# A change to a kernel

A Trainium2 kernel in Tile for eight cores. Each change is traced through the code before it is run; then its result is given, and at the end why.

## The inputs

From the reference program:

~~~python
D_MODEL = 1024
BATCH = 1
SEQ = 256
DEPTH = 1
CHUNK = 64
Q_BLOCK = 128
EPS = 1e-6
N_HEADS = 16
N_KV_HEADS = 4
HEAD_DIM = 64
ROPE_DIM = HEAD_DIM // 4
ROPE_THETA = 500000.0
IDX_HEADS = 8
IDX_DIM = 64
TOPK_MAX = 256
SSD_D_INNER = 2 * D_MODEL
SSD_HEAD_DIM = 64
SSD_HEADS = SSD_D_INNER // SSD_HEAD_DIM
SSD_GROUPS = 4
SSD_STATE = 128
SSD_CONV = 4
SSD_XBC = SSD_D_INNER + 2 * SSD_GROUPS * SSD_STATE
N_EXPERT_GROUPS = 4
EXPERTS_PER_GROUP = 8
EXPERT_TOPK = 2
EXPERT_HIDDEN = 256
Q_W = N_HEADS * HEAD_DIM
KV_W = N_KV_HEADS * HEAD_DIM
IQ_W = IDX_HEADS * IDX_DIM
SPLITS = (Q_W, KV_W, KV_W, IQ_W, IDX_DIM, IDX_HEADS, SSD_D_INNER, SSD_XBC, SSD_HEADS, D_MODEL, D_MODEL)
IN_PROJ_W = sum(SPLITS)
kernel_name = "hybrid_dsa_ssd_hiermoe_block"
~~~

The reference program's inputs, by name, type and shape, before any split over the cores:

~~~text
x: bfloat16 [1, 256, 1024]
attn_norm: bfloat16 [1, 1024]
w_in: bfloat16 [1, 1024, 9320]
q_norm: bfloat16 [1, 64]
k_norm: bfloat16 [1, 64]
idx_k_norm: bfloat16 [1, 64]
conv_w: bfloat16 [1, 4, 3072]
conv_b: bfloat16 [1, 3072]
dt_bias: bfloat16 [1, 32]
a_log: bfloat16 [1, 32]
d_skip: bfloat16 [1, 32]
ssd_norm: bfloat16 [1, 2048]
w_attn_branch: bfloat16 [1, 1024, 1024]
w_ssd_branch: bfloat16 [1, 2048, 1024]
w_out: bfloat16 [1, 1024, 1024]
ffn_norm: bfloat16 [1, 1024]
w_route_group: bfloat16 [1, 1024, 4]
b_route_group: bfloat16 [1, 4]
w_route_expert: bfloat16 [1, 1024, 32]
b_route_expert: bfloat16 [1, 32]
w_gate: bfloat16 [1, 4, 8, 1024, 256]
w_up: bfloat16 [1, 4, 8, 1024, 256]
w_down: bfloat16 [1, 4, 8, 256, 1024]
~~~

## The kernel

This version passes the check below. Parts that the changes do not touch are left out, as marked.

~~~python
import numpy as np
import concourse.bass as bass
from concourse import mybir
from concourse.kernels.custom_comms import mesh
F32 = mybir.dt.float32
BF = mybir.dt.bfloat16
ACT = mybir.ActivationFunctionType
ALU = mybir.AluOpType
AX = mybir.AxisListType
G = [list(range(8))]
C8 = ("core_a", "core_b", "hbm")
NEG = -1.0e30
EPS = 1e-6
# ... lines 14 to 21 left out
def _tables():
    half = 8
    inv = np.float32(500000.0) ** (-np.arange(half, dtype=np.float32) * np.float32(2.0) / np.float32(16))
    ang = np.arange(256, dtype=np.float32)[:, None] * inv[None, :].astype(np.float32)
    c, s = np.cos(ang.astype(np.float64)), np.sin(ang.astype(np.float64))
    cos = np.ones((128, 256)); sin = np.zeros((128, 256)); perm = np.zeros((128, 128))
    for b in (0, 64):
        for d in range(8):
            cos[b + d] = c[:, d]; cos[b + 8 + d] = c[:, d]
            sin[b + d] = -s[:, d]; sin[b + 8 + d] = s[:, d]
            perm[b + d, b + 8 + d] = 1; perm[b + 8 + d, b + d] = 1
    i = np.arange(128)
    ident = np.eye(128)
# ... lines 35 to 65 stand in the diff
        S.preload_act_table_set("natural_log_exp_and_others")
        xt = st("xt", [128, 2, 1024], BF, tag="xt")
# ... lines 68 to 120 stand in the diff
        w_z = wload("w_z", pid * 256 + 2120, 256)
        w_g = st("w_g", [128, 8, 2, 128], BF)
        Q.dma_start(out=w_g[:, :, 0, :], in_=wi[:, :, bass.ds(pid * 128 + 7272, 128)])
        Q.dma_start(out=w_g[:, :, 1, :], in_=wi[:, :, bass.ds(pid * 128 + 8296, 128)])
        wa = st("wa", [128, 8, 128], BF)
        Q.dma_start(out=wa[:], in_=ins["w_attn_branch"][0].rearrange("(k p) n -> p k n", p=128))
        ws = st("ws", [128, 16, 128], BF)
        Q.dma_start(out=ws[:], in_=ins["w_ssd_branch"][0].rearrange("(k p) n -> p k n", p=128))
        wo = st("wo", [128, 8, 1024], BF)
        Q.dma_start(out=wo[:], in_=ins["w_out"][0].rearrange("(k p) n -> p k n", p=128))
        wrb = st("wrb", [128, 8, 36], BF)
        Q.dma_start(out=wrb[:, :, 0:4], in_=ins["w_route_group"][0].rearrange("(k p) n -> p k n", p=128))
        Q.dma_start(out=wrb[:, :, 4:36], in_=ins["w_route_expert"][0].rearrange("(k p) n -> p k n", p=128))
        wg, wu, wd = [], [], []
        for e in range(4):
            for lst, nm in ((wg, "w_gate"), (wu, "w_up")):
                w = st(f"{nm}{e}", [128, 8, 256], BF)
                Q.dma_start(out=w[:], in_=ins[nm][0, 0, e].rearrange("(k p) n -> p k n", p=128))
                lst.append(w)
        wdA = st("wdA", [128, 4, 2, 1024], BF, tag="wA")
        for e in range(4):
            Q.dma_start(out=wdA[:, e], in_=ins["w_down"][0, 0, e].rearrange("(k p) n -> p k n", p=128))
            wd.append(wdA[:, e])
        o = 0
        def tb(n):
# ... lines 146 to 168 stand in the diff
        for kk in range(2):
            tp = ps("tp", BF)
# ... lines 171 to 177 stand in the diff
                S.activation(xhl[:, k, 0, :], src, ACT.Copy, scale=gA[:, k:k + 1])
                V.scalar_tensor_tensor(xhl[:, k, 1, :], src, gA[:, k:k + 1], xhl[:, k, 0, :], op0=ALU.mult, op1=ALU.subtract)
        op_ = ps("op_", BF)
        for k in range(8):
            T.transpose(op_[:, k * 32:(k + 1) * 32], xo[:, k * 128:(k + 1) * 128], identb[0:32, 0:32])
        V.tensor_copy(xoT[:].rearrange("p k q -> p (k q)"), op_[:, 0:256])
        xog = tm("xog", [128, 8, 32])
        V.tensor_tensor(xog[:], xoT[:], gA[:].unsqueeze(2).to_broadcast([128, 8, 32]), ALU.mult)
        V.tensor_copy(xohl[:, :, 0, :], xog[:])
        V.tensor_tensor(xohl[:, :, 1, :], xog[:], xohl[:, :, 0, :], ALU.subtract)
        ss = st("ss", [128, 2])
        junk = st("junk", [128, 1024], BF)
        for t in range(2):
            S.activation(junk[:], xt[:, t, :], ACT.Square, accum_out=ss[:, t:t + 1])
# ... lines 192 to 239 stand in the diff
            t1 = tm(nm + "t1", [128, w])
            P.tensor_tensor(t1[:], n, c, ALU.mult)
            t2 = tm(nm + "t2", [128, w])
            V.tensor_tensor(t2[:], pp_[:, 0:w], s_, ALU.mult)
# ... lines 244 to 250 stand in the diff
                for hl in range(2):
                    T.matmul(iqp[:, j * 32:(j + 1) * 32], lhsT=w_i[:, k, j * 128:(j + 1) * 128], rhs=xohl[:, k, hl, :], start=(k == 0 and hl == 0), stop=(k == 7 and hl == 1))
        xo4 = st("xo4", [128, 8, 2, 128], BF)
        for j in range(4):
            P.tensor_copy(xo4[:, :, :, j * 32:(j + 1) * 32], xohl[:])
        iwp = ps("iwp")
# ... lines 257 to 263 stand in the diff
        for a in range(2):
            P.tensor_copy(cs4[:, a, :].rearrange("p (j q) -> p j q", j=4), cso[:, a, :].unsqueeze(1).to_broadcast([128, 4, 32]))
        iqT = rope("iq", iqs[:], cs4[:, 0, :], cs4[:, 1, :], 128)
        iws = st("iws", [128, 2])
        iwj = st("iwj", [128, 8])
        for a, mk in enumerate((mske, msko)):
            V.scalar_tensor_tensor(iwj[:], iwp[:, 0:8], 1.0, mk, op0=ALU.mult, op1=ALU.mult, accum_out=iws[:, a:a + 1])
        wdg = st("wdg", [128, 2, 32])
        rel = st("rel", [128, 2, 256])
        for a in range(2):
            V.tensor_scalar(wdg[:, a, :], sel, iws[:, a:a + 1], None, op0=ALU.mult)
            sp = ps("sp")
            T.matmul(sp[:, 0:256], lhsT=iqT[a * 64:(a + 1) * 64, :], rhs=ikT[a * 64:(a + 1) * 64, :], start=True, stop=True)
            S.activation(rel[:, a, :], sp[:, 0:256], ACT.Relu)
        scp = ps("scp")
        for a in range(2):
            T.matmul(scp[0:32, 0:256], lhsT=wdg[:, a, :], rhs=rel[:, a, :], start=a == 0, stop=a == 1)
        wk = st("wk", [32, 256])
        V.tensor_tensor(wk[:], scp[0:32, 0:256], adm[:], ALU.add)
        m8 = st("m8", [32, 8])
        for _ in range(8):
            V.max(m8[:], wk[:])
            V.match_replace(wk[:], m8[:], wk[:], -3.0e38)
# ... lines 287 to 306 stand in the diff
        hvf = st("hvf", [128, 3, 4])
# ... lines 308 to 315 stand in the diff
        S.activation(dab[:], dab[:], ACT.Exp)
        S.activation(dab[:], dab[:], ACT.Ln, bias=1.0)
        Aab = st("Aab", [128, 4])
        S.activation(Aab[:], hvf[:, 1, :], ACT.Exp)
        dtv = st("dtv", [128, 2, 4])
        V.scalar_tensor_tensor(dtv[:], dtb[:], 0.0, dab[:], op0=ALU.max, op1=ALU.add)
        dtA = st("dtA", [128, 2, 4])
        V.scalar_tensor_tensor(dtA[:], dtv[:], -1.0, Aab[:].unsqueeze(1).to_broadcast([128, 2, 4]), op0=ALU.mult, op1=ALU.mult)
# ... lines 324 to 327 left out
        P.memset(xc[:, :, 0:3], 0.0)
        sc = st("sc", [128, 4, 256], tag="xt")
        lhs = [lambda k: w_x[:, k, 0:128], lambda k: w_x[:, k, 128:256], lambda k: w_B[:, k, :], lambda k: w_C[:, k, :]]
        for i in (2, 3, 0, 1):
            p_ = projT("xp", lhs[i])
            V.tensor_tensor(xc[:, i, 3:259], p_[:, 0:256], RS[:], ALU.mult)
            acc = tm(f"acc{i}", [128, 256])
            S.activation(acc[:], xc[:, i, 0:256], ACT.Identity, scale=cwv[:, 4 * i:4 * i + 1], bias=cbv[:, i:i + 1])
            for j in range(1, 4):
                V.scalar_tensor_tensor(acc[:], xc[:, i, j:j + 256], cwv[:, 4 * i + j:4 * i + j + 1], acc[:], op0=ALU.mult, op1=ALU.add)
            th = tm(f"th{i}", [128, 256])
            S.activation(th[:], acc[:], ACT.Tanh, scale=0.5)
            V.scalar_tensor_tensor(sc[:, i, :], th[:], 1.0, acc[:], op0=ALU.add, op1=ALU.mult)
        Gs = st("Gs", [128, 384])
        gp = ps("gp")
        T.matmul(gp[:, 0:256], lhsT=sc[:, 2, 0:128], rhs=sc[:, 3, :], start=True, stop=True)
        gp2 = ps("gp2")
        T.matmul(gp2[:, 0:128], lhsT=sc[:, 2, 128:256], rhs=sc[:, 3, 128:256], start=True, stop=True)
        S.activation(Gs[:, 0:256], gp[:, 0:256], ACT.Copy, scale=0.25)
# ... lines 347 to 365 stand in the diff
            V.tensor_tensor(zz[:], zp[:, 0:256], RS[:], ALU.mult)
            zt = tm(f"zt{i}", [128, 256])
            S.activation(zt[:], zz[:], ACT.Tanh, scale=0.5)
            V.scalar_tensor_tensor(zs[:, i, :], zt[:], 1.0, zz[:], op0=ALU.add, op1=ALU.mult)
# ... lines 370 to 397 stand in the diff
                T.matmul(oo[:, 128:256], lhsT=Xd[:, 1, h * 64:(h + 1) * 64], rhs=dec[:, 256:384], start=False, stop=True)
            ya_ = tm(f"ya{i}", [128, 256])
            V.scalar_tensor_tensor(ya_[:], sc[:, i, :], Dc[:, i:i + 1], yp[:, 0:256], op0=ALU.mult, op1=ALU.add)
            V.tensor_tensor(ya_[:], ya_[:], zs[:, i, :], ALU.mult)
            S.activation(ysq[:, i, :], ya_[:], ACT.Square)
            S.activation(yS[:, i, 0, :], ya_[:], ACT.Copy, scale=gS[:, i:i + 1])
            V.scalar_tensor_tensor(yS[:, i, 1, :], ya_[:], gS[:, i:i + 1], yS[:, i, 0, :], op0=ALU.mult, op1=ALU.subtract)
# ... lines 405 to 454 stand in the diff
        V.tensor_scalar(Rg[:], Rg[:], 0.5, None, op0=ALU.mult)
        mg = st("mg", [128, 8, 2, 2, 16], BF)
        mgp = []
        for t in range(2):
            sl = slice(t * 128, (t + 1) * 128)
            sg = ps("sg")
            for g in range(4):
                n_ = 0
                for R in (2 * g, 2 * g + 1):
                    for i in range(2):
                        for hl in range(2):
                            T.matmul(sg[:, g * 128:(g + 1) * 128], lhsT=YS[:, R, i, hl, sl], rhs=ws[:, 2 * R + i, :], start=n_ == 0, stop=n_ == 7)
                            n_ += 1
            m1 = tm(f"m1{t}", [128, 128])
            V.tensor_scalar(m1[:], sg[:, 0:128], Rg[:, t, 0:1], None, op0=ALU.mult)
            for g in range(1, 4):
                V.scalar_tensor_tensor(m1[:], sg[:, g * 128:(g + 1) * 128], Rg[:, t, g:g + 1], m1[:], op0=ALU.mult, op1=ALU.add)
            V.scalar_tensor_tensor(m1[:], gts[:, t, 128:256], 1.0, m1[:], op0=ALU.add, op1=ALU.mult)
            mgp.append(m1)
        for t in range(2):
            sl = slice(t * 128, (t + 1) * 128)
            pa = ps("pa")
            for R in range(8):
                for hl in range(2):
                    T.matmul(pa[:, 0:128], lhsT=YA[:, R, hl, sl], rhs=wa[:, R, :], start=(R == 0 and hl == 0), stop=(R == 7 and hl == 1))
            m2 = tm(f"m2{t}", [128, 128])
            V.scalar_tensor_tensor(m2[:], gts[:, t, 0:128], 1.0, pa[:, 0:128], op0=ALU.add, op1=ALU.mult)
            V.tensor_tensor(m2[:], m2[:], mgp[t][:], ALU.add)
            tp2 = ps("tp2")
            T.transpose(tp2[:, 0:128], m2[:], ident)
            src = tp2[:, 0:128].rearrange("p (s q) -> p s q", s=8)
            S.activation(mg[:, :, 0, t, :], src, ACT.Copy)
            V.tensor_tensor(mg[:, :, 1, t, :], src, mg[:, :, 0, t, :], ALU.subtract)
        MG = st("MG", [128, 8, 64], BF)
        mesh.tile_mesh_alltoall_device(tc, MG[:], mg[:].rearrange("p s a b q -> p s (a b q)"), "R p S f -> S p R f", replica_groups=G)
        xp1 = ps("xp1")
        for d in range(8):
            for R in range(8):
                T.matmul(xp1[:, d * 64:(d + 1) * 64], lhsT=wo[:, R, d * 128:(d + 1) * 128], rhs=MG[:, R, :], start=R == 0, stop=R == 7)
        x1 = st("x1", [128, 8, 32])
        xv = xp1[:].rearrange("p (d a q) -> p d a q", d=8, a=2)
        V.scalar_tensor_tensor(x1[:], xv[:, :, 0, :], 0.5, xoT[:], op0=ALU.mult, op1=ALU.add)
        V.scalar_tensor_tensor(x1[:], xv[:, :, 1, :], 0.5, x1[:], op0=ALU.mult, op1=ALU.add)
        sq1 = tm("sq1", [128, 8, 32])
        S.activation(sq1[:], x1[:], ACT.Square)
# ... lines 500 to 525 stand in the diff
        ge = st("ge", [32, 4])
        S.activation(ge[:], lg[:, 0:4], ACT.Exp, bias=gm[:, 1:2], accum_out=gm[:, 2:3])
        goh = st("goh", [32, 4])
        V.tensor_scalar(goh[:], lg[:, 0:4], gm[:, 0:1], NEG, op0=ALU.is_lt, op1=ALU.mult)
        el = st("el", [32, 32])
        V.tensor_tensor(el[:].rearrange("p (g e) -> p g e", g=4), lg[:, 4:36].rearrange("p (g e) -> p g e", g=4), goh[:].unsqueeze(2).to_broadcast([32, 4, 8]), ALU.add)
# ... lines 532 to 535 left out
        S.activation(nv[:, 1:2], t8[:, 1:2], ACT.Exp, bias=nv[:, 0:1])
        V.tensor_scalar(nv[:, 1:2], nv[:, 1:2], 1.0, gm[:, 2:3], op0=ALU.add, op1=ALU.mult)
        V.reciprocal(nv[:, 2:3], nv[:, 1:2])
        V.tensor_scalar(nv[:, 2:3], nv[:, 2:3], 0.5, None, op0=ALU.mult)
        ex = st("ex", [32, 32])
        S.activation(ex[:], el[:], ACT.Exp, bias=nv[:, 0:1])
        cm = st("cm", [32, 32])
        V.scalar_tensor_tensor(cm[:], el[:], t8[:, 1:2], ex[:], op0=ALU.is_ge, op1=ALU.mult)
# ... lines 544 to 556 stand in the diff
            for f in range(2):
                fs = slice(f * 128, (f + 1) * 128)
                ap_ = ps("ap_")
                for k in range(8):
                    T.matmul(ap_[:, 0:256], lhsT=wg[e][:, k, fs], rhs=HT[:, :, k * 32:(k + 1) * 32], start=k == 0, stop=k == 7)
                up_ = ps("up_")
                for k in range(8):
                    T.matmul(up_[:, 0:256], lhsT=wu[e][:, k, fs], rhs=HT[:, :, k * 32:(k + 1) * 32], start=k == 0, stop=k == 7)
                th = tm(f"eth{e}{f}", [128, 256])
                S.activation(th[:], ap_[:, 0:256], ACT.Tanh, scale=0.5)
                V.scalar_tensor_tensor(th[:], th[:], 1.0, ap_[:, 0:256], op0=ALU.add, op1=ALU.mult)
                V.tensor_tensor(th[:], th[:], up_[:, 0:256], ALU.mult)
                a = st(f"act{e}{f}", [128, 256], BF)
                P.tensor_tensor(a[:].rearrange("p (r q) -> p r q", r=8), th[:].rearrange("p (r q) -> p r q", r=8), CB[:, :, e, :], ALU.mult)
                acts.append(a)
        po = st("po", [128, 8, 8, 32], BF, tag="w_x")
        for d in range(8):
            dp = ps("dp")
# ... lines 575 to 577 left out
            src = dp[:, 0:256].rearrange("p (s q) -> p s q", s=8)
            if d % 2:
                S.activation(dst, src, ACT.Copy)
            else:
                V.tensor_copy(dst, src)
        PO = st("PO", [128, 8, 256], BF, tag="w_z")
# ... lines 584 to 590 stand in the diff
        for i in range(2):
            ft = ps("ft")
            for d4 in range(4):
                T.transpose(ft[0:32, d4 * 128:(d4 + 1) * 128], fin[:, i * 4 + d4, :], ident)
            if i:
                S.activation(fo[:, i * 512:(i + 1) * 512], ft[0:32, :], ACT.Copy)
            else:
                V.tensor_copy(fo[:, 0:512], ft[0:32, :])
        FO = st("FO", [32, 8, 1024], BF, tag="big")
        mesh.tile_mesh_allgather_device(tc, FO[:], fo[:], "R p f -> S p R f", replica_groups=G)
# ... lines 601 to 604 stand in the diff
~~~

## The check

Each version is built for the chip and then run in the instruction-level simulator with its race detector on. The run must end, and the outputs must be finite and agree with the reference within bounds. A version can fail by a data race, a semaphore race, a deadlock, NaN or inf, wrong values, a read of memory that it has not written, or a refusal by the build. The simulator fills memory that was never written with NaN and refuses most reads of bytes that still belong to an earlier tile. Tile gives a tile its slot at its first write; tiles of one tag take their slots in the order in which the code first writes them, while other ready work may be reordered; a deadlock over slots is found when the kernel is built.

## Change 1, to the kernel above

~~~diff
--- before.py
+++ after.py
@@ -35,31 +35,43 @@
     tri = (i[:, None] <= i[None, :]) * 1.0
     negm = np.where(i[None, :] < i[:, None], NEG, 0.0)
     blk = ((i[:, None] // 64) == (i[None, :] // 64)) / 64.0
+    sel3 = np.zeros((128, 4, 128))
+    for h in range(4):
+        for j in range(3):
+            sel3[32 * j + h, h, :] = 1
+    u0 = np.concatenate([tri, np.ones((128, 128)), np.ones((128, 128))], 1)
+    c16 = np.zeros((128, 2, 16)); s16 = np.zeros((128, 2, 16))
+    for t in range(2):
+        c16[:, t, 0:8] = c[t * 128:(t + 1) * 128]; c16[:, t, 8:16] = c16[:, t, 0:8]
+        s16[:, t, 0:8] = -s[t * 128:(t + 1) * 128]; s16[:, t, 8:16] = s[t * 128:(t + 1) * 128]
     sel = ((i[:, None] % 32) == np.arange(32)[None, :]) * 1.0
     mske = (np.arange(8)[None, :] == 2 * (i[:, None] // 32)) * 1.0
     msko = (np.arange(8)[None, :] == 2 * (i[:, None] // 32) + 1) * 1.0
-    tab = np.concatenate([ident, perm, blk, cos, sin, tri, negm, sel, mske, msko], 1).astype(np.float32)
+    tab = np.concatenate([ident, perm, c16.reshape(128, 32), s16.reshape(128, 32), u0, sel, mske, msko], 1).astype(np.float32)
+    tabb = np.concatenate([ident, negm, negm, sel3.reshape(128, 512)], 1)
     r = np.arange(256)
     adm = np.where((r[None, :] // 64) <= (r[:, None] // 64), 0.0, NEG).astype(np.float32)
-    return tab, adm, np.concatenate([cos, sin], 1).astype(np.float32)
+    return tab, adm, np.concatenate([cos, sin], 1).astype(np.float32), tabb
 def kernel(tc, ins, outs):
     nc = tc.nc
     V, S, P, T, Q = nc.vector, nc.scalar, nc.gpsimd, nc.tensor, nc.sync
     out = outs[0][0]
-    tab_np, adm_np, cs_np = _tables()
+    import ml_dtypes
+    tab_np, adm_np, cs_np, tabb_np = _tables()
     tab_d = nc.inline_tensor(tab_np, name="k_tab")
     adm_d = nc.inline_tensor(adm_np, name="k_adm")
     cs_d = nc.inline_tensor(cs_np, name="k_cs")
+    tabb_d = nc.inline_tensor(tabb_np.astype(ml_dtypes.bfloat16), name="k_tabb")
     pid = Q.partition_id()
     grp = pid // 2
+    pidp = P.partition_id()
+    grpp = pidp // 2
     with tc.sbuf_pool(name="sb", bufs=1) as sb, tc.sbuf_pool(name="sp_", bufs=12) as sp_, tc.sbuf_pool(name="lp_", bufs=4) as lp_, tc.psum_pool(name="pp", bufs=8) as pp:
-        szs = {}
         def st(name, shape, dt=F32, tag=None):
-            szs[name] = int(np.prod(shape[1:])) * (4 if dt == F32 else 2)
             return sb.tile(shape, dt, name=name, tag=tag or name)
         def tm(name, shape, dt=F32):
             n = int(np.prod(shape[1:])) * (4 if dt == F32 else 2)
-            assert n <= 1536
+            assert n <= 2048
             return (lp_ if n > 1024 else sp_).tile(shape, dt, name=name, tag="x")
         def ps(name, dt=F32):
             return pp.tile([128, 512 if dt == F32 else 1024], dt, name=name, tag="b")
@@ -68,53 +80,50 @@
         x = ins["x"][0]
         for t in range(2):
             Q.dma_start(out=xt[:, t, :], in_=x[t * 128:(t + 1) * 128, :])
-        vec = st("vec", [37, 128], BF)
-        Q.dma_start(out=vec[0:8, :], in_=ins["attn_norm"][0].rearrange("(k p) -> k p", p=128))
-        xo = st("xo", [32, 1024], BF)
-        for t in range(2):
-            Q.dma_start(out=xo[t * 16:(t + 1) * 16, :], in_=x[bass.ds(pid * 16 + t * 128, 16), :])
+        tabb = st("tabb", [128, tabb_np.shape[1]], BF)
+        S.dma_start(out=tabb[:], in_=tabb_d[:, :])
+        gAb = st("gAb", [128, 8], BF)
+        S.dma_start(out=gAb[:], in_=ins["attn_norm"][0].rearrange("(k p) -> p k", p=128))
         tab = st("tab", [128, tab_np.shape[1]])
-        Q.dma_start(out=tab[:], in_=tab_d[:, :])
+        S.dma_start(out=tab[:], in_=tab_d[:, :])
         wi = ins["w_in"][0].rearrange("(k p) n -> p k n", p=128)
-        def wload(name, off, n):
-            w = st(name, [128, 8, n], BF)
+        def wload(name, off, n, tag=None):
+            w = st(name, [128, 8, n], BF, tag=tag)
             Q.dma_start(out=w[:], in_=wi[:, :, bass.ds(off, n)])
             return w
-        wA = st("wA", [128, 8, 968], BF, tag="wA")
-        w_i, w_q, w_k, w_ik = wA[:, :, 0:584], wA[:, :, 584:712], wA[:, :, 712:840], wA[:, :, 840:968]
-        Q.dma_start(out=w_i, in_=wi[:, :, 1536:2120])
-        Q.dma_start(out=w_q, in_=wi[:, :, bass.ds(pid * 128, 128)])
-        for j in range(2):
-            Q.dma_start(out=w_ik[:, :, j * 64:(j + 1) * 64], in_=wi[:, :, 2048:2112])
-        for j in range(2):
-            Q.dma_start(out=w_k[:, :, j * 64:(j + 1) * 64], in_=wi[:, :, bass.ds(grp * 64 + 1024, 64)])
-        Q.dma_start(out=vec[8:16, :], in_=ins["ffn_norm"][0].rearrange("(k p) -> k p", p=128))
+        wA = st("wA", [128, 8, 848], BF, tag="wA")
+        w_i = wA
+        Q.dma_start(out=wA[:, :, 584:712], in_=wi[:, :, bass.ds(pid * 128, 128)])
+        Q.dma_start(out=wA[:, :, 712:776], in_=wi[:, :, bass.ds(grp * 64 + 1024, 64)])
+        Q.dma_start(out=wA[:, :, 776:840], in_=wi[:, :, bass.ds(grp * 64 + 1280, 64)])
+        Q.dma_start(out=wA[:, :, 0:584], in_=wi[:, :, 1536:2120])
+        Q.dma_start(out=wA[:, :, 840:844], in_=wi[:, :, bass.ds(pid * 4 + 7240, 4)])
+        xo = st("xo", [32, 1024], BF)
+        for t in range(2):
+            P.dma_start(out=xo[t * 16:(t + 1) * 16, :], in_=x[bass.ds(pidp * 16 + t * 128, 16), :])
+        gB1 = st("gB1", [128, 3, 64], BF)
+        for j, nm in enumerate(["idx_k_norm", "q_norm", "k_norm"]):
+            P.dma_start(out=gB1[:, j, :], in_=ins[nm][:, :].to_broadcast([128, 64]))
+        adm = st("adm", [32, 256])
+        cso = st("cso", [128, 2, 32])
+        cs_v = cs_d[:, :].rearrange("p (a t) -> p a t", a=2)
+        for t in range(2):
+            P.dma_start(out=cso[:, :, t * 16:(t + 1) * 16], in_=cs_v[:, :, bass.ds(pidp * 16 + t * 128, 16)])
+            P.dma_start(out=adm[t * 16:(t + 1) * 16, :], in_=adm_d[bass.ds(pidp * 16 + t * 128, 16), :])
+        hv = st("hv", [128, 3, 4], BF)
+        for j, nm in enumerate(["dt_bias", "a_log", "d_skip"]):
+            P.dma_start(out=hv[:, j, :], in_=ins[nm][:, bass.ds(pidp * 4, 4)].to_broadcast([128, 4]))
+        vec = st("vec", [30, 128], BF)
         cw = ins["conv_w"][0]
         cb = ins["conv_b"]
-        for j, off in enumerate([pid * 256, pid * 256 + 128, grp * 128 + 2048, grp * 128 + 2560]):
-            Q.dma_start(out=vec[16 + 4 * j:20 + 4 * j, :], in_=cw[:, bass.ds(off, 128)])
-            Q.dma_start(out=vec[32 + j:33 + j, :], in_=cb[:, bass.ds(off, 128)])
-        vec2 = st("vec2", [5, 128], BF)
-        for j in range(2):
-            Q.dma_start(out=vec2[j:j + 1, :], in_=ins["ssd_norm"][:, bass.ds(pid * 256 + 128 * j, 128)])
-        for j, nm in enumerate(["q_norm", "k_norm", "idx_k_norm"]):
-            for hh in range(2):
-                Q.dma_start(out=vec2[2 + j:3 + j, hh * 64:hh * 64 + 64], in_=ins[nm][:, :])
-        hv = st("hv", [128, 3, 4], BF)
-        for j, nm in enumerate(["dt_bias", "a_log", "d_skip"]):
-            Q.dma_start(out=hv[:, j, :], in_=ins[nm][:, bass.ds(pid * 4, 4)].to_broadcast([128, 4]))
+        P.dma_start(out=vec[0:8, :], in_=ins["ffn_norm"][0].rearrange("(k p) -> k p", p=128))
+        for j, off in enumerate([pidp * 256, pidp * 256 + 128, grpp * 128 + 2048, grpp * 128 + 2560]):
+            P.dma_start(out=vec[8 + 4 * j:12 + 4 * j, :], in_=cw[:, bass.ds(off, 128)])
+            P.dma_start(out=vec[24 + j:25 + j, :], in_=cb[:, bass.ds(off, 128)])
+        P.dma_start(out=vec[28:30, :], in_=ins["ssd_norm"][0, bass.ds(pidp * 256, 256)].rearrange("(j p) -> j p", p=128))
         rb = st("rb", [32, 36], BF)
-        Q.dma_start(out=rb[:, 0:4], in_=ins["b_route_group"][:, :].to_broadcast([32, 4]))
-        Q.dma_start(out=rb[:, 4:36], in_=ins["b_route_expert"][:, :].to_broadcast([32, 32]))
-        w_vd = st("w_vd", [128, 8, 68], BF)
-        Q.dma_start(out=w_vd[:, :, 0:64], in_=wi[:, :, bass.ds(grp * 64 + 1280, 64)])
-        Q.dma_start(out=w_vd[:, :, 64:68], in_=wi[:, :, bass.ds(pid * 4 + 7240, 4)])
-        adm = st("adm", [32, 256])
-        cso = st("cso", [128, 2, 32])
-        cs_v = cs_d.rearrange("p (a t) -> p a t", a=2) if hasattr(cs_d, "rearrange") else cs_d[:, :].rearrange("p (a t) -> p a t", a=2)
-        for t in range(2):
-            Q.dma_start(out=adm[t * 16:(t + 1) * 16, :], in_=adm_d[bass.ds(pid * 16 + t * 128, 16), :])
-            Q.dma_start(out=cso[:, :, t * 16:(t + 1) * 16], in_=cs_v[:, :, bass.ds(pid * 16 + t * 128, 16)])
+        P.dma_start(out=rb[:, 0:4], in_=ins["b_route_group"][:, :].to_broadcast([32, 4]))
+        P.dma_start(out=rb[:, 4:36], in_=ins["b_route_expert"][:, :].to_broadcast([32, 32]))
         w_B = wload("w_B", grp * 128 + 6216, 128)
         w_C = wload("w_C", grp * 128 + 6728, 128)
         w_x = wload("w_x", pid * 256 + 4168, 256)
@@ -146,23 +155,22 @@
             nonlocal o
             a = tab[:, o:o + n]; o += n
             return a
-        ident, perm, blk, cosT, sinT, tri, negm, sel, mske, msko = [tb(n) for n in (128, 128, 128, 256, 256, 128, 128, 32, 8, 8)]
-        identb = st("identb", [128, 128], BF)
-        V.tensor_copy(identb[:], ident)
-        negb = st("negb", [128, 128], BF)
-        V.tensor_copy(negb[:], negm)
-        ones = st("ones", [128, 256])
+        ident, perm, c16, s16, u0, sel, mske, msko = [tb(n) for n in (128, 128, 32, 32, 384, 32, 8, 8)]
+        tri = u0[:, 0:128]
+        identb, neg2 = tabb[:, 0:128], tabb[:, 128:384]
+        sel3 = tabb[0:96, 384:896]
+        ones = st("ones", [128, 128])
         V.memset(ones[:], 1.0)
         onesb = st("onesb", [128, 128], BF)
         V.memset(onesb[:], 1.0)
-        mhalf = st("mhalf", [128, 256])
-        P.memset(mhalf[:], -0.5)
+        mhalf = st("mhalf", [128, 8])
+        V.memset(mhalf[:], -0.5)
+        eps = st("eps", [128, 1])
+        V.memset(eps[:], EPS)
         def rpow(o_, i_, shape_ap):
             P.tensor_tensor(o_, i_, shape_ap, ALU.pow)
-        vp = ps("vp", BF)
-        T.transpose(vp[:, 0:8], vec[0:8, :], identb[0:8, 0:8])
         gA = st("gA", [128, 8])
-        V.tensor_copy(gA[:], vp[:, 0:8])
+        V.tensor_copy(gA[:], gAb[:])
         xhl = st("xhl", [128, 8, 2, 256], BF)
         xohl = st("xohl", [128, 8, 2, 32], BF)
         xoT = st("xoT", [128, 8, 32])
@@ -171,7 +179,7 @@
             for k4 in range(4):
                 k = kk * 4 + k4
                 for t in range(2):
-                    T.transpose(tp[:, k4 * 256 + t * 128:k4 * 256 + (t + 1) * 128], xt[:, t, k * 128:(k + 1) * 128], identb[:])
+                    T.transpose(tp[:, k4 * 256 + t * 128:k4 * 256 + (t + 1) * 128], xt[:, t, k * 128:(k + 1) * 128], identb)
             for k4 in range(4):
                 k = kk * 4 + k4
                 src = tp[:, k4 * 256:(k4 + 1) * 256]
@@ -192,48 +200,26 @@
         ms = st("ms", [128, 2])
         V.tensor_scalar(ms[:], ss[:], 1.0 / 1024, EPS, op0=ALU.mult, op1=ALU.add)
         rstd = st("rstd", [128, 2])
-        rpow(rstd[:], ms[:], mhalf[:, 0:2])
+        S.activation(rstd[:], ms[:], ACT.Ln)
+        S.activation(rstd[:], rstd[:], ACT.Exp, scale=-0.5)
         RS = st("RS", [128, 256])
         rsp = ps("rsp")
         for t in range(2):
             dg = tm(f"dg{t}", [128, 128])
             V.tensor_scalar(dg[:], ident, rstd[:, t:t + 1], None, op0=ALU.mult)
-            T.matmul(rsp[:, t * 128:(t + 1) * 128], lhsT=ones[:, 0:128], rhs=dg[:], start=True, stop=True)
+            T.matmul(rsp[:, t * 128:(t + 1) * 128], lhsT=ones[:], rhs=dg[:], start=True, stop=True)
         S.activation(RS[:], rsp[:, 0:256], ACT.Copy)
         vp2 = ps("vp2", BF)
-        T.transpose(vp2[:, 0:36], vec[0:36, :], identb[0:36, 0:36])
-        T.transpose(vp2[:, 40:45], vec2[:], identb[0:5, 0:5])
-        vv = st("vv", [128, 48])
-        V.tensor_copy(vv[:, 0:36], vp2[:, 0:36])
-        V.tensor_copy(vv[:, 40:45], vp2[:, 40:45])
-        gF = vv[:, 8:16]
-        cwv = vv[:, 16:32]
-        cbv = vv[:, 32:36]
-        gS = vv[:, 40:42]
-        gq8 = st("gq8", [128, 1])
-        V.tensor_scalar(gq8[:], vv[:, 42:43], 0.125, None, op0=ALU.mult)
-        gk = vv[:, 43:44]
-        gi = vv[:, 44:45]
+        T.transpose(vp2[:, 0:30], vec[:], identb[0:30, 0:30])
+        vv = st("vv", [128, 30])
+        V.tensor_copy(vv[:], vp2[:, 0:30])
+        gF, cwv, cbv, gS = vv[:, 0:8], vv[:, 8:24], vv[:, 24:28], vv[:, 28:30]
         def projT(name, lhs):
             p_ = ps(name)
             for k in range(8):
                 for hl in range(2):
                     T.matmul(p_[:, 0:256], lhsT=lhs(k), rhs=xhl[:, k, hl, :], start=(k == 0 and hl == 0), stop=(k == 7 and hl == 1))
             return p_
-        def normrope(nm, p_, g):
-            a = tm(nm + "a", [128, 256])
-            V.tensor_tensor(a[:], p_[:, 0:256], RS[:], ALU.mult)
-            sq = tm(nm + "sq", [128, 256])
-            S.activation(sq[:], a[:], ACT.Square)
-            mp = ps(nm + "mp")
-            T.matmul(mp[:, 0:256], lhsT=blk, rhs=sq[:], start=True, stop=True)
-            me = tm(nm + "me", [128, 256])
-            V.tensor_scalar(me[:], mp[:, 0:256], EPS, None, op0=ALU.add)
-            r = tm(nm + "r", [128, 256])
-            rpow(r[:], me[:], mhalf[:])
-            n = tm(nm + "n", [128, 256])
-            V.scalar_tensor_tensor(n[:], a[:], g, r[:], op0=ALU.mult, op1=ALU.mult)
-            return rope(nm, n[:], cosT, sinT, 256)
         def rope(nm, n, c, s_, w):
             pp_ = ps(nm + "pp")
             T.matmul(pp_[:, 0:w], lhsT=perm, rhs=n, start=True, stop=True)
@@ -244,7 +230,51 @@
             f = st(nm + "f", [128, w])
             V.tensor_tensor(f[:], t1[:], t2[:], ALU.add)
             return f
-        ikp = projT("ikp", lambda k: w_ik[:, k, :])
+        def projN(name, w, n):
+            r = []
+            for t in range(2):
+                p_ = ps(name)
+                for k in range(8):
+                    for hl in range(2):
+                        T.matmul(p_[:, 0:n], lhsT=xhl[:, k, hl, t * 128:(t + 1) * 128], rhs=w(k), start=(k == 0 and hl == 0), stop=(k == 7 and hl == 1))
+                r.append(p_)
+            return r
+        pn = projN("pn", lambda k: wA[:, k, 512:844], 332)
+        gB = st("gB", [128, 5, 64])
+        P.tensor_copy(gB[:, 0:2, :], gB1[:, 0, :].unsqueeze(1).to_broadcast([128, 2, 64]))
+        P.tensor_scalar(gB[:, 2:4, :], gB1[:, 1, :].unsqueeze(1).to_broadcast([128, 2, 64]), 0.125, None, op0=ALU.mult)
+        P.tensor_copy(gB[:, 4, :], gB1[:, 2, :])
+        A = st("A", [128, 2, 5, 64])
+        hss = st("hss", [128, 2, 5])
+        for t in range(2):
+            sc_ = rstd[:, t:t + 1]
+            S.activation(A[:, t, 0:2, :], pn[t][:, 0:64].unsqueeze(1).to_broadcast([128, 2, 64]), ACT.Copy, scale=sc_)
+            S.activation(A[:, t, 2:5, :].rearrange("p h d -> p (h d)"), pn[t][:, 72:264], ACT.Copy, scale=sc_)
+            sq = tm("sq", [128, 5, 64])
+            V.tensor_tensor(sq[:], A[:, t], A[:, t], ALU.mult)
+            V.reduce_sum(hss[:, t, :], sq[:], axis=AX.X)
+        hr = st("hr", [128, 2, 5])
+        S.activation(hr[:], hss[:], ACT.Ln, scale=1.0 / 64, bias=eps[:])
+        S.activation(hr[:], hr[:], ACT.Exp, scale=-0.5)
+        for t in range(2):
+            V.tensor_tensor(A[:, t], A[:, t], hr[:, t, :].unsqueeze(2).to_broadcast([128, 5, 64]), ALU.mult)
+            V.tensor_tensor(A[:, t], A[:, t], gB[:], ALU.mult)
+            c_ = c16[:, t * 16:(t + 1) * 16].unsqueeze(1).to_broadcast([128, 5, 16])
+            r1_ = st(f"rp1{t}", [128, 5, 16])
+            r2_ = st(f"rp2{t}", [128, 5, 16])
+            V.tensor_tensor(r1_[:], A[:, t, :, 0:16], c_, ALU.mult)
+            for j in range(2):
+                V.tensor_tensor(r2_[:, :, j * 8:j * 8 + 8], A[:, t, :, 8 - j * 8:16 - j * 8], s16[:, t * 16 + j * 8:t * 16 + j * 8 + 8].unsqueeze(1).to_broadcast([128, 5, 8]), ALU.mult)
+            V.tensor_tensor(A[:, t, :, 0:16], r1_[:], r2_[:], ALU.add)
+        ikT = st("ikT", [128, 256])
+        hT = st("hT", [64, 3, 256])
+        for t in range(2):
+            tq = ps("tq")
+            T.transpose(tq[:, 0:128], A[:, t, 0:2, :].rearrange("p h d -> p (h d)"), ident)
+            for h in range(3):
+                T.transpose(tq[0:64, 128 + h * 128:256 + h * 128], A[:, t, 2 + h, :], ident)
+            S.activation(ikT[:, t * 128:(t + 1) * 128], tq[:, 0:128], ACT.Copy)
+            V.tensor_copy(hT[:, :, t * 128:(t + 1) * 128], tq[0:64, 128:512].rearrange("p (h n) -> p h n", h=3))
         iqp = ps("iqp")
         for j in range(4):
             for k in range(8):
@@ -257,7 +287,6 @@
         for k in range(8):
             for hl in range(2):
                 T.matmul(iwp[:, 0:8], lhsT=xo4[:, k, hl, :], rhs=w_i[:, k, 576:584], start=(k == 0 and hl == 0), stop=(k == 7 and hl == 1))
-        ikT = normrope("ik", ikp, gi)
         iqs = st("iqs", [128, 128])
         S.activation(iqs[:], iqp[:, 0:128], ACT.Copy)
         cs4 = st("cs4", [128, 2, 128])
@@ -287,20 +316,7 @@
         mb = st("mb", [32, 256], BF)
         V.tensor_scalar(mb[:], wk[:], -1.0e38, NEG, op0=ALU.is_gt, op1=ALU.mult)
         MB = st("MB", [128, 2, 256], BF)
-        for t in range(2):
-            mesh.tile_mesh_allgather_device(tc, MB[:, t, :], mb[t * 16:(t + 1) * 16, :], "R p k -> S (R p) k", replica_groups=G)
-        kT = normrope("k", projT("kp", lambda k: w_k[:, k, :]), gk)
-        qT = normrope("q", projT("qp", lambda k: w_q[:, k, :]), gq8[:])
-        def projN(name, w, n):
-            r = []
-            for t in range(2):
-                p_ = ps(name)
-                for k in range(8):
-                    for hl in range(2):
-                        T.matmul(p_[:, 0:n], lhsT=xhl[:, k, hl, t * 128:(t + 1) * 128], rhs=w(k), start=(k == 0 and hl == 0), stop=(k == 7 and hl == 1))
-                r.append(p_)
-            return r
-        vdp = projN("vdp", lambda k: w_vd[:, k, :], 68)
+        mesh.tile_mesh_allgather_device(tc, MB[:], mb[:], "R (t p) k -> S (R p) t k", sizes={"t": 2}, replica_groups=G, stream="a")
         VP = st("VP", [128, 2, 2, 128])
         P.memset(VP[:], 0.0)
         dtb = st("dtb", [128, 2, 4])
@@ -308,8 +324,8 @@
         V.tensor_copy(hvf[:], hv[:])
         for t in range(2):
             for hh in range(2):
-                S.activation(VP[:, t, hh, hh * 64:hh * 64 + 64], vdp[t][:, 0:64], ACT.Copy, scale=rstd[:, t:t + 1])
-            V.scalar_tensor_tensor(dtb[:, t, :], vdp[t][:, 64:68], rstd[:, t:t + 1], hvf[:, 0, :], op0=ALU.mult, op1=ALU.add)
+                S.activation(VP[:, t, hh, hh * 64:hh * 64 + 64], pn[t][:, 264:328], ACT.Copy, scale=rstd[:, t:t + 1])
+            V.scalar_tensor_tensor(dtb[:, t, :], pn[t][:, 328:332], rstd[:, t:t + 1], hvf[:, 0, :], op0=ALU.mult, op1=ALU.add)
         dab = st("dab", [128, 2, 4])
         V.tensor_scalar(dab[:], dtb[:], -1.0, None, op0=ALU.mult)
         V.tensor_tensor(dab[:], dab[:], dtb[:], ALU.min)
@@ -347,19 +363,28 @@
         S.activation(Gs[:, 256:384], gp2[:, 0:128], ACT.Copy, scale=0.25)
         acp = ps("acp")
         T.matmul(acp[:, 0:4], lhsT=tri, rhs=dtA[:, 0, :], start=True, stop=True)
-        acp2 = ps("acp2")
-        T.matmul(acp2[:, 0:4], lhsT=ones[:, 0:128], rhs=dtA[:, 0, :], start=True, stop=False)
-        T.matmul(acp2[:, 0:4], lhsT=tri, rhs=dtA[:, 1, :], start=False, stop=True)
+        T.matmul(acp[:, 4:8], lhsT=ones[:], rhs=dtA[:, 0, :], start=True, stop=False)
+        T.matmul(acp[:, 4:8], lhsT=tri, rhs=dtA[:, 1, :], start=False, stop=True)
         nac = st("nac", [128, 2, 4])
-        V.tensor_scalar(nac[:, 0, :], acp[:, 0:4], -1.0, None, op0=ALU.mult)
-        V.tensor_scalar(nac[:, 1, :], acp2[:, 0:4], -1.0, None, op0=ALU.mult)
-        Xd = st("Xd", [128, 2, 256])
+        V.tensor_scalar(nac[:].rearrange("p a h -> p (a h)"), acp[:, 0:8], -1.0, None, op0=ALU.mult)
+        att = ps("att")
+        T.matmul(att[0:4, 0:384], lhsT=dtA[:, 0, :], rhs=u0, start=True, stop=False)
+        T.matmul(att[0:4, 128:384], lhsT=dtA[:, 1, :], rhs=u0[:, 0:128].unsqueeze(1).to_broadcast([128, 2, 128]), start=False, stop=True)
+        a3 = st("a3", [96, 384], BF)
+        P.memset(a3[:], 0.0)
+        ar = st("ar", [4, 384])
+        V.tensor_copy(a3[0:4, :], att[0:4, 0:384])
+        V.tensor_tensor(ar[:], att[0:4, 0:384], a3[0:4, :], ALU.subtract)
+        V.tensor_copy(a3[32:36, :], ar[:])
+        V.tensor_tensor(ar[:], ar[:], a3[32:36, :], ALU.subtract)
+        V.tensor_copy(a3[64:68, :], ar[:])
+        Xd = st("Xd", [128, 2, 256], tag="xo")
         for t in range(2):
             xtp = ps("xtp")
             for i in range(2):
                 T.transpose(xtp[:, i * 128:(i + 1) * 128], sc[:, i, t * 128:(t + 1) * 128], ident)
             V.tensor_tensor(Xd[:, t, :].rearrange("p (h d) -> p h d", h=4), xtp[:, 0:256].rearrange("p (h d) -> p h d", h=4), dth[:, t, :].unsqueeze(2).to_broadcast([128, 4, 64]), ALU.mult)
-        zs = st("zs", [128, 2, 256])
+        zs = st("zs", [128, 2, 256], tag="junk")
         for i in range(2):
             zp = projT("zp", lambda k: w_z[:, k, i * 128:(i + 1) * 128])
             zz = tm(f"zz{i}", [128, 256])
@@ -370,28 +395,21 @@
         Dc = st("Dc", [128, 2])
         V.tensor_scalar(Dc[0:64, :], hvf[0:64, 2, 0::2], 0.5, None, op0=ALU.mult)
         V.tensor_scalar(Dc[64:128, :], hvf[64:128, 2, 1::2], 0.5, None, op0=ALU.mult)
-        yS = st("yS", [128, 2, 2, 256], BF)
+        ySx = st("ySx", [128, 1028], BF)
+        yS = ySx[:, 0:1024].rearrange("p (a b f) -> p a b f", a=2, b=2)
         sspp = ps("sspp")
-        ysq = st("ysq", [128, 2, 256])
+        ysq = st("ysq", [128, 2, 256], tag="rel")
         for i in range(2):
             yp = ps("yp")
             for h2 in range(2):
                 h = 2 * i + h2
                 bp = ps("bp")
-                ab = [dtA[:, t, h:h + 1].to_broadcast([128, 128]) for t in range(2)]
-                T.matmul(bp[:, 0:128], lhsT=ab[0], rhs=tri, start=True, stop=False)
-                T.matmul(bp[:, 0:128], lhsT=identb[:], rhs=negb[:], start=False, stop=True)
-                bq = ps("bq")
-                T.matmul(bq[:, 0:128], lhsT=ab[0], rhs=ones[:, 0:128], start=True, stop=False)
-                T.matmul(bq[:, 0:128], lhsT=ab[1], rhs=tri, start=False, stop=True)
-                br = ps("br")
-                T.matmul(br[:, 0:128], lhsT=ab[0], rhs=ones[:, 0:128], start=True, stop=False)
-                T.matmul(br[:, 0:128], lhsT=ab[1], rhs=tri, start=False, stop=False)
-                T.matmul(br[:, 0:128], lhsT=identb[:], rhs=negb[:], start=False, stop=True)
+                T.matmul(bp[:, 0:384], lhsT=sel3[:, h * 128:(h + 1) * 128], rhs=a3[:], start=True, stop=False)
+                T.matmul(bp[:, 0:128], lhsT=identb, rhs=neg2[:, 0:128], start=False, stop=False)
+                T.matmul(bp[:, 256:384], lhsT=identb, rhs=neg2[:, 0:128], start=False, stop=True)
                 dec = tm(f"dec{h}", [128, 384])
-                S.activation(dec[:, 0:128], bp[:, 0:128], ACT.Exp, bias=nac[:, 0, h:h + 1])
-                S.activation(dec[:, 128:256], bq[:, 0:128], ACT.Exp, bias=nac[:, 0, h:h + 1])
-                S.activation(dec[:, 256:384], br[:, 0:128], ACT.Exp, bias=nac[:, 1, h:h + 1])
+                S.activation(dec[:, 0:256], bp[:, 0:256], ACT.Exp, bias=nac[:, 0, h:h + 1])
+                S.activation(dec[:, 256:384], bp[:, 256:384], ACT.Exp, bias=nac[:, 1, h:h + 1])
                 V.tensor_tensor(dec[:], dec[:], Gs[:], ALU.mult)
                 oo = yp[h2 * 64:(h2 + 1) * 64, :]
                 T.matmul(oo[:, 0:256], lhsT=Xd[:, 0, h * 64:(h + 1) * 64], rhs=dec[:, 0:256], start=True, stop=False)
@@ -405,50 +423,58 @@
         for t in range(2):
             for i in range(2):
                 T.matmul(sspp[:, t:t + 1], lhsT=ysq[:, i, t * 128:(t + 1) * 128], rhs=ones[:, 0:1], start=i == 0, stop=i == 1)
-        ssl = st("ssl", [128, 2])
-        V.tensor_copy(ssl[:], sspp[:, 0:2])
-        YS = st("YS", [128, 8, 2, 2, 256], BF, tag="big")
-        SSA = st("SSA", [128, 8, 2])
-        mesh.tile_mesh_allgather_device(tc, YS[:].rearrange("p r a b f -> p r (a b f)"), yS[:].rearrange("p a b f -> p (a b f)"), "R p f -> S p R f", replica_groups=G)
-        mesh.tile_mesh_allgather_device(tc, SSA[:], ssl[:], "R p f -> S p R f", replica_groups=G)
-        gts = st("gts", [128, 2, 256])
+        V.tensor_copy(ySx[:, 1024:1028].bitcast(F32), sspp[:, 0:2])
+        YSx = st("YSx", [128, 8, 1028], BF, tag="big")
+        YS = YSx[:, :, 0:1024].rearrange("p r (a b f) -> p r a b f", a=2, b=2)
+        mesh.tile_mesh_allgather_device(tc, YSx[:], ySx[:], "R p f -> S p R f", replica_groups=G, stream="s")
+        gts = st("gts", [128, 2, 256], tag="A")
         gpp = projN("gpp", lambda k: w_g[:, k, :, :].rearrange("p a n -> p (a n)"), 256)
         rsh = st("rsh", [128, 2])
         V.tensor_scalar(rsh[:], rstd[:], 0.5, None, op0=ALU.mult)
         for t in range(2):
             S.activation(gts[:, t, :], gpp[t][:, 0:256], ACT.Tanh, scale=rsh[:, t:t + 1])
         yap = ps("yap")
-        nm_ = st("nm_", [128, 4]); sm_ = st("sm_", [128, 4]); rc_ = st("rc_", [128, 4])
+        nm_ = st("nm_", [128, 2, 2]); sm_ = st("sm_", [128, 2, 2]); rc_ = st("rc_", [128, 2, 2])
+        lps, pes = [], []
+        for t in range(2):
+            n = 128 * (t + 1)
+            lp = ps("lp")
+            T.matmul(lp[:, 0:2 * n], lhsT=identb, rhs=MB[:, t, 0:n].unsqueeze(1).to_broadcast([128, 2, n]), start=True, stop=False)
+            for h in range(2):
+                T.matmul(lp[:, h * n:(h + 1) * n], lhsT=hT[:, h, t * 128:(t + 1) * 128], rhs=hT[:, 2, 0:n], start=False, stop=h == 1)
+            lps.append(lp)
+        for t in range(2):
+            n = 128 * (t + 1)
+            lv = lps[t][:, 0:2 * n].rearrange("p (h n) -> p h n", h=2)
+            V.reduce_max(nm_[:, t, :], lv, axis=AX.X)
+            V.tensor_scalar(nm_[:, t, :], nm_[:, t, :], -1.0, None, op0=ALU.mult)
+            pe = tm(f"pe{t}", [128, 2, n])
+            for h in range(2):
+                S.activation(pe[:, h, :], lv[:, h, :], ACT.Exp, bias=nm_[:, t, h:h + 1], accum_out=sm_[:, t, h:h + 1])
+            V.reciprocal(rc_[:, t, :], sm_[:, t, :])
+            for h in range(2):
+                V.tensor_scalar(pe[:, h, :], pe[:, h, :], rc_[:, t, h:h + 1], None, op0=ALU.mult)
+            pes.append(pe)
         for h in range(2):
-            pr = slice(h * 64, h * 64 + 64)
             pt = ps("pt")
-            for t in range(2):
-                n = 128 * (t + 1)
-                c = h * 2 + t
-                lp = ps("lp")
-                T.matmul(lp[:, 0:n], lhsT=qT[pr, t * 128:(t + 1) * 128], rhs=kT[pr, 0:n], start=True, stop=False)
-                T.matmul(lp[:, 0:n], lhsT=identb[:], rhs=MB[:, t, 0:n], start=False, stop=True)
-                V.reduce_max(nm_[:, c:c + 1], lp[:, 0:n], axis=AX.X)
-                V.tensor_scalar(nm_[:, c:c + 1], nm_[:, c:c + 1], -1.0, None, op0=ALU.mult)
-                pe = tm(f"pe{c}", [128, n])
-                S.activation(pe[:], lp[:, 0:n], ACT.Exp, bias=nm_[:, c:c + 1], accum_out=sm_[:, c:c + 1])
-                V.reciprocal(rc_[:, c:c + 1], sm_[:, c:c + 1])
-                V.tensor_scalar(pe[:], pe[:], rc_[:, c:c + 1], None, op0=ALU.mult)
-                for kt in range(t + 1):
-                    col = t * 128 if kt == 0 else 256
-                    T.transpose(pt[:, col:col + 128], pe[:, kt * 128:(kt + 1) * 128], ident)
+            T.transpose(pt[:, 0:128], pes[0][:, h, :], ident)
+            T.transpose(pt[:, 128:256], pes[1][:, h, 0:128], ident)
+            T.transpose(pt[:, 256:384], pes[1][:, h, 128:256], ident)
             pT = tm(f"pT{h}", [128, 384])
-            S.activation(pT[:], pt[:, 0:384], ACT.Copy)
+            if h:
+                S.activation(pT[:], pt[:, 0:384], ACT.Copy)
+            else:
+                V.tensor_copy(pT[:], pt[:, 0:384])
             T.matmul(yap[:, 0:256], lhsT=VP[:, 0, h, :], rhs=pT[:, 0:256], start=h == 0, stop=False)
             T.matmul(yap[:, 128:256], lhsT=VP[:, 1, h, :], rhs=pT[:, 256:384], start=False, stop=h == 1)
         yA = st("yA", [128, 2, 256], BF)
         S.activation(yA[:, 0, :], yap[:, 0:256], ACT.Copy)
         V.tensor_tensor(yA[:, 1, :], yap[:, 0:256], yA[:, 0, :], ALU.subtract)
         YA = st("YA", [128, 8, 2, 256], BF, tag="xc")
-        mesh.tile_mesh_allgather_device(tc, YA[:].rearrange("p r a f -> p r (a f)"), yA[:].rearrange("p a f -> p (a f)"), "R p f -> S p R f", replica_groups=G)
+        mesh.tile_mesh_allgather_device(tc, YA[:].rearrange("p r a f -> p r (a f)"), yA[:].rearrange("p a f -> p (a f)"), "R p f -> S p R f", replica_groups=G, stream="a")
         Rg = st("Rg", [128, 2, 4])
         ssg = st("ssg", [128, 2, 4])
-        sv = SSA[:].rearrange("p (g two) t -> p t g two", two=2)
+        sv = YSx[:, :, 1024:1028].bitcast(F32).rearrange("p (g two) t -> p t g two", two=2)
         V.tensor_tensor(ssg[:], sv[:, :, :, 0], sv[:, :, :, 1], ALU.add)
         V.tensor_scalar(ssg[:], ssg[:], 1.0 / 2048, EPS, op0=ALU.mult, op1=ALU.add)
         rpow(Rg[:], ssg[:], mhalf[:, 0:8].rearrange("p (a b) -> p a b", a=2))
@@ -500,26 +526,28 @@
         sr = st("sr", [128, 32])
         V.reduce_sum(sr[:], sq1[:].rearrange("p d q -> p q d"), axis=AX.X)
         np_ = ps("np_")
-        T.matmul(np_[:, 0:32], lhsT=ones[:, 0:128], rhs=sr[:], start=True, stop=True)
-        r1 = st("r1", [128, 32])
-        V.tensor_scalar(r1[:], np_[:, 0:32], 1.0 / 1024, EPS, op0=ALU.mult, op1=ALU.add)
-        rpow(r1[:], r1[:], mhalf[:, 0:32])
+        T.matmul(np_[0:32, 0:1], lhsT=sr[:], rhs=ones[:, 0:1], start=True, stop=True)
+        r1 = st("r1", [32, 1])
+        V.tensor_scalar(r1[:], np_[0:32, 0:1], 1.0 / 1024, EPS, op0=ALU.mult, op1=ALU.add)
+        rpow(r1[:], r1[:], mhalf[0:32, 0:1])
+        rd = st("rd", [32, 32])
+        V.tensor_scalar(rd[:], ident[0:32, 0:32], r1[:], None, op0=ALU.mult)
+        rpb = ps("rpb")
+        T.matmul(rpb[:, 0:32], lhsT=ones[0:32, :], rhs=rd[:], start=True, stop=True)
         hg = tm("hg", [128, 8, 32])
         V.tensor_tensor(hg[:], x1[:], gF.unsqueeze(2).to_broadcast([128, 8, 32]), ALU.mult)
         h16 = st("h16", [128, 8, 32], BF)
-        r1b = r1[:].unsqueeze(1).to_broadcast([128, 8, 32])
+        r1b = rpb[:, 0:32].unsqueeze(1).to_broadcast([128, 8, 32])
         V.tensor_tensor(h16[:], hg[:], r1b, ALU.mult)
         HT = st("HT", [128, 8, 256], BF, tag="xo4")
         mesh.tile_mesh_allgather_device(tc, HT[:], h16[:].rearrange("p d q -> p (d q)"), "R p f -> S p R f", replica_groups=G)
-        hf = st("hf", [128, 8, 32])
-        V.tensor_tensor(hf[:], hg[:], r1b, ALU.mult)
         wrf = st("wrf", [128, 8, 36])
         P.tensor_copy(wrf[:], wrb[:])
         rp = ps("rp")
         for d in range(8):
-            T.matmul(rp[0:32, 0:36], lhsT=hf[:, d, :], rhs=wrf[:, d, :], start=d == 0, stop=d == 7)
+            T.matmul(rp[0:32, 0:36], lhsT=hg[:, d, :], rhs=wrf[:, d, :], start=d == 0, stop=d == 7)
         lg = st("lg", [32, 36])
-        V.tensor_tensor(lg[:], rp[0:32, 0:36], rb[:], ALU.add)
+        V.scalar_tensor_tensor(lg[:], rp[0:32, 0:36], r1[:], rb[:], op0=ALU.mult, op1=ALU.add)
         gm = st("gm", [32, 4])
         V.reduce_max(gm[:, 0:1], lg[:, 0:4], axis=AX.X)
         V.tensor_scalar(gm[:, 1:2], gm[:, 0:1], -1.0, None, op0=ALU.mult)
@@ -544,13 +572,13 @@
         V.tensor_scalar(cm[:], cm[:], nv[:, 2:3], None, op0=ALU.mult)
         cd = st("cd", [32, 32, 32], BF)
         V.tensor_tensor(cd[:], cm[:].unsqueeze(2).to_broadcast([32, 32, 32]), ident[0:32, 0:32].unsqueeze(1).to_broadcast([32, 32, 32]), ALU.mult)
-        cbs = st("cbs", [128, 8, 128], BF)
+        cbs = st("cbs", [128, 8, 128], BF, tag="w_B")
         cdf = cd[:].rearrange("p a b -> p (a b)")
         for i in range(2):
             cp = ps("cp")
             T.matmul(cp[:], lhsT=onesb[0:32, :], rhs=cdf[:, i * 512:(i + 1) * 512], start=True, stop=True)
             S.activation(cbs[:].rearrange("p s f -> p (s f)")[:, i * 512:(i + 1) * 512], cp[:], ACT.Copy)
-        CB = st("CB", [128, 8, 4, 32], BF)
+        CB = st("CB", [128, 8, 4, 32], BF, tag="w_C")
         mesh.tile_mesh_alltoall_device(tc, CB[:].rearrange("p r e q -> p r (e q)"), cbs[:], "R p S f -> S p R f", replica_groups=G)
         acts = []
         for e in range(4):
@@ -584,7 +612,7 @@
         mesh.tile_mesh_alltoall_device(tc, PO[:], po[:].rearrange("p s d q -> p s (d q)"), "R p S f -> S p R f", replica_groups=G)
         fp = ps("fp")
         for R in range(8):
-            T.matmul(fp[:, 0:256], lhsT=identb[:], rhs=PO[:, R, :], start=R == 0, stop=R == 7)
+            T.matmul(fp[:, 0:256], lhsT=identb, rhs=PO[:, R, :], start=R == 0, stop=R == 7)
         fin = st("fin", [128, 8, 32])
         V.tensor_tensor(fin[:].rearrange("p d q -> p (d q)"), fp[:, 0:256], x1[:].rearrange("p d q -> p (d q)"), ALU.add)
         fo = st("fo", [32, 1024], BF)
@@ -601,4 +629,3 @@
         ov = out.rearrange("(t r q) n -> t q r n", t=2, r=8)
         for t in range(2):
             Q.dma_start(out=ov[t], in_=FO[t * 16:(t + 1) * 16, :, :])
-        print(sum(szs.values()), sorted(szs.items(), key=lambda t: -t[1])[:40])
~~~

### Trace

1. The diff, in order.
- `_tables`: adds `sel3`, `u0`, `c16`, `s16`; `tab` has 752 columns, `tabb` (bf16) 896.
- Header: a fourth inline tensor, `pidp`/`grpp` on GpSimd; `tm` limit 2048.
- Loads: some move to `S` and `P` queues; `wA` becomes [128,8,848]; `vec` has 30 rows; `gB1` is new; `vec2`, `w_vd` go.
- Constants: `identb`, `neg2`, `sel3` are views; `mhalf` is [128,8]; `eps` is new; `rstd` comes from Ln/Exp.
- `normrope` is replaced by `projN("pn")`, `A`, `hss`, `hr`, `gB`, `ikT`, `hT`.
- One allgather for `MB`, stream "a".
- SSD: `acp` holds two groups; `att`, `a3`, `ar` are new; `bp` is one bank per head; tags `xo`, `junk`, `rel` are reused.
- `ySx`/`YSx` carry the sums by bitcast; `gts` takes tag `A`.
- Attention: two heads share one `lp`; `pes` list.
- FFN norm: `r1` [32,1], `rd`, `rpb`; `hf` is dropped; `cbs`, `CB` take tags `w_B`, `w_C`.

2. Do table widths agree? 128+128+32+32+384+32+8+8 = 752, equal to the `tb` list. `tabb`: 128+128+128+512 = 896; `neg2` is 128:384, `sel3` is 384:896. Both agree.

3. Are the `wA` columns right? Columns 512:576 hold input 2048:2112 (index key), 576:584 the index weights, 584:712 q, 712:776 k, 776:840 v, 840:844 dt. In `pn` (from 512) those are 0:64, 64:72, 72:200, 200:264, 264:328, 328:332. The reads `[:, 72:264]`, `[:, 264:328]`, `[:, 328:332]` match. 332 fp32 fit one bank. Columns 844:848 are unwritten and nothing reads them.

4. Vector rows: ffn 0:8, conv 8..23, bias 24..27, ssd 28..29. The views `vv[:, 0:8]`, `8:24`, `24:28`, `28:30` match, and `cwv[:, 4*i+j]` finds tap j of block i. `vec[:]` is full before its transpose.

5. Norm and rope. `A` heads: 0,1 index key twice; 2,3 q; 4 k. `gB` gives 0:2 idx, 2:4 q times 0.125, 4 k, matching `gB1`'s order. `hr` = exp(-0.5 ln(hss/64+eps)), with `eps` set by memset. Rope j=0 writes r2[0:8] = A[8:16]·(-s); j=1 writes r2[8:16] = A[0:8]·s. The old `perm` gave the same. For t=1, `c16[:, 16:32]` holds rows 128..255.

6. Transposes: `tq` takes 128 columns for the index key and 3×128 for q, q, k: exactly 512. `ikT` has the key on partitions 0:64 and 64:128, as `ikT[a*64:...]` needs. ScalarE and VectorE both read `tq`; the tile framework serialises two engines on one bank.

7. PSUM slots. Could `pn` tiles, held until `VP` and `dtb`, starve eight slots? Tiles from `pn`: pn, pn, tq, tq, iqp, iwp, iqpp, sp, sp, scp. The late readers of `pn` need only `rstd`, `hvf` and `VP`'s memset, none of which depends on `sp`, so they may run ahead; the transient tiles also free in turn. No cycle. In attention the order is lp0, lp1, pt0, yap, pt1, at most five.

8. `lp_` pool: `sq` 1280 B, `dec`/`pT` 1536 B, `pe1` 2048 B, four slots. `pe1` lives until the second head's transposes while only `pT0` is needed beside it. `pe0` is 1024 B in `sp_`. Closed.

9. SSD sums. `att` first matmul: A0·[tri, ones, ones]; the second adds A1·tri to 128:256 and 256:384. Only the first has `start=True`, so the second adds where bits are set. `acp[:, 4:8]` with `start=True` clears the bank's bits, yet 0:4 is complete and its data stays. This agrees with the Trainium skill's PSUM page: bits are cleared, not data.

10. Three-part split. `a3` rows 0:4, 32:36, 64:68 carry high, middle, low parts; the memset zeroes the rest. `sel3[32j+h, h]` picks them, K = 96. Masks fall on 0:128 and 256:384; the unmasked 128:256 is the full block. `dec[:, 0:256]` uses `nac[:, 0]`, `256:384` uses `nac[:, 1]`, as before.

11. Operand legality in `V.tensor_tensor(ar[:], ar[:], a3[32:36, :], ALU.subtract)`: both inputs are in SBUF, one starting in quadrant 0, the other in quadrant 1. The Trainium skill's VectorE page says such an instruction can hang together with a later exposed one, and that the vendor's back end refuses it with NCC_IBIR297. The tile framework accepts this form outside staggered loops and makes the later endangered Vector instructions wait; no critical section or loop surrounds it here. The hang is therefore closed; a refusal remains possible if the build runs that back-end check, which the printed lines do not settle. `att[0:4]` with `a3[0:4]` is one PSUM and one SBUF input, legal.

12. Reused tags. `Xd` 2048 B in `xo` 2048; `zs` in `junk` 2048; `ysq` in `rel` 2048; `gts` 2048 in `A` 2560; `cbs`, `CB` 2048 in `w_B`, `w_C` 2048. Each earlier tile's last reader (transposes, squares, `scp`, `projT`) precedes and does not depend on the new one. `CB` is a remote destination; the same helper already receives into reused slots such as `PO`. Its body is not printed.

13. `ySx`: 1028 bf16, sums at byte 2048, 4-byte aligned; block stride 2056 B, also a multiple of 4. `bitcast(F32)` gives [128,2] and [128,8,2]. Low halves of the floats can look like bf16 NaN, but a same-dtype copy only moves them and no arithmetic reads them as bf16.

14. The `MB` gather: local row t*16+p of core R goes to partition R*16+p, slot t, that is token t*128+R*16+p. Same map as the two old calls. The `stream` and `sizes` handling is inside the helper, which is left out.

15. Attention: `lp` t=1 is 2×256 = 512 fp32. The mask is first with `start=True`, then each head adds to its own half. `VP` and `pT` columns follow the old layout: q0k0, q1k0, q1k1. One yap group per bank.

16. FFN norm: `np_[0:32, 0:1]` is srᵀ·ones; `rd` is diag(r1); `rpb` = onesᵀ·rd broadcasts r1 over 128 partitions. `lg` = r1·(hg·w)+rb equals the old product. `h16` takes one PSUM input. `hg` stays live until `rp`; it is one of twelve slots.

17. Space: `wA` -1920 B, `w_vd` -1088, `ones` -512, `mhalf` about -1000, against `A` 2560, `hT` 3072, `lp_` +2048, with several tags merged and the index key, q and k rope tiles of `normrope` gone. Growth is not indicated.

18. Weighing: values, shapes, banks and slots all close. The riskiest new access is the cross-quadrant subtraction of step 11, closed against a hang by the framework's added waits but still exposed to a build refusal; the helper's new arguments are the second unknown. The forecast is that the version passes, with a build refusal as the main alternative.

Verdict before the run: it passes the check (chance of passing: 62 in 100).

### Result

The version produced NaN or inf.

~~~text
concourse.bass_interp.WorkerFailure: Worker process crashed during simulation: 2 (exit code 1), 3 (exit code 1), 5 (exit code 1), 7 (exit code 1)
Worker 2 raised bass_rust.NonfiniteError: ySx_725 has 1 nan elements, 0.0007599708171206226%
(The other workers' errors are in this exception's `raised`, and on stderr.)
~~~

## Trying a fix

Step 13 saw that low halves of the sums can look like bf16 NaN, but wrongly called that harmless. Worker 2 reports one nan element in ySx_725; 0.00076 percent is one of 128 × 1028. The line `V.tensor_copy(ySx[:, 1024:1028].bitcast(F32), sspp[:, 0:2])` stores fp32 words in a BF tile, and the gather takes `ySx[:]` as bf16, so a low half with all exponent bits set counts as NaN. The other columns would bring more than one fault if the arithmetic were broken. The repair must put genuine bf16 numbers there. High and low parts fit the same four columns and match the form of `yS`; the bitcast in `sv` is the same slip on the receiving side and becomes a sum of the parts.

~~~diff
--- before.py
+++ after.py
@@ -424,5 +424,6 @@
             for i in range(2):
                 T.matmul(sspp[:, t:t + 1], lhsT=ysq[:, i, t * 128:(t + 1) * 128], rhs=ones[:, 0:1], start=i == 0, stop=i == 1)
-        V.tensor_copy(ySx[:, 1024:1028].bitcast(F32), sspp[:, 0:2])
+        V.tensor_copy(ySx[:, 1024:1026], sspp[:, 0:2])
+        V.tensor_tensor(ySx[:, 1026:1028], sspp[:, 0:2], ySx[:, 1024:1026], ALU.subtract)
         YSx = st("YSx", [128, 8, 1028], BF, tag="big")
         YS = YSx[:, :, 0:1024].rearrange("p r (a b f) -> p r a b f", a=2, b=2)
@@ -475,5 +476,7 @@
         Rg = st("Rg", [128, 2, 4])
         ssg = st("ssg", [128, 2, 4])
-        sv = YSx[:, :, 1024:1028].bitcast(F32).rearrange("p (g two) t -> p t g two", two=2)
+        ssr = st("ssr", [128, 8, 2])
+        V.tensor_tensor(ssr[:], YSx[:, :, 1024:1026], YSx[:, :, 1026:1028], ALU.add)
+        sv = ssr[:].rearrange("p (g two) t -> p t g two", two=2)
         V.tensor_tensor(ssg[:], sv[:, :, :, 0], sv[:, :, :, 1], ALU.add)
         V.tensor_scalar(ssg[:], ssg[:], 1.0 / 2048, EPS, op0=ALU.mult, op1=ALU.add)
~~~

All 1028 columns now hold finite bf16 numbers, and the two parts keep a sum to about 2^-17 of its size, the precision `yS` already has. The width and the gather are unchanged; `ssr` adds 64 bytes per partition. The subtraction has one PSUM and one SBUF input, as in `yA`. The run stopped before attention and the later collectives could be judged, so a race on stream "a" or "s" or a value fault may still show; passing is more likely. Chance of passing: 77 in 100.

The patched version passed the check.

The pass confirms that storing a bf16 head and remainder cures the fault; it was not run on a chip. The patch gives up some precision of the sums and keeps the single gather. It answers the check alone: it mends no value that a chip would get wrong. The second hunk, which unpacks the parts, was not tested alone. The bitcast in `sv` was no slip: it takes back the bytes that the sender wrote, and it has to change only because the sender's layout does. "The repair must put genuine bf16 numbers there" is too strong: a separate fp32 gather, as before the change, would also do. "All exponent bits set" alone can be infinity; NaN also needs a nonzero fraction.

## Why change 1 failed

The deciding rule is read from the message, whose percentage counts the bf16 elements of the whole tile: an element is tested for finiteness in the dtype in which it is read, here bf16, even where the value is only moved. The message names the tile and not the instruction; that the gather's bf16 read meets the test is inferred, since the helper's body is not printed. A low half reads as a bf16 NaN when its bits 7 to 14 are all one and bits 0 to 6 are not all zero. Before the change the sums went through `ssl` and `SSA`, fp32 tiles with their own gather.

On a chip only the checker objects: by the printed code the gather has bf16 on both sides, and the receiver bitcasts the bytes back to the same finite fp32.

The trace in hindsight. Step 13 assumed without checking that the checker tests only arithmetic. The check lists NaN or inf as a failure of its own, beside wrong values, and the printed code shows `ySx` declared `BF`, the fp32 write through `.bitcast(F32)` and the whole tile passed to the gather. Each core has 256 nearly random low halves, each with a chance of about 1 in 258; counting them on all eight cores would have made a NaN almost certain.

Step 18 then ranked the subtraction of step 11 as riskiest. The patched version keeps `V.tensor_tensor(ar[:], ar[:], a3[32:36, :], ALU.subtract)`, so this check does not refuse it.

Step 17 counts 1920 bytes saved by the smaller `wA`. The tag `wA` also holds `wdA`, 16384 bytes per partition and larger than `wA` before or after the change, and tiles of one tag share a slot of the largest size, so nothing is saved there. This did not decide the result.

To carry over. When a change packs fp32 values into a bf16 tile by bitcast and the tile is then read or sent as bf16, read each 16-bit half as bf16 and count how many low halves are effectively random. The simulator's finiteness check can fail on such a half although it is only moved.
